# Attention softmax moved to two-bank score tiles, with the PSUM pools of the attention, DSA and FFN phases re-divided

A Trainium2 kernel in Tile, reviewed for correctness before it was run.

## The reference

~~~python
import jax, jax.numpy as jnp
from jax import lax
import numpy as np
D_MODEL = 1024
BATCH = 1
SEQ = 1024
DEPTH = 1
HEAD_DIM = 64
ROPE_DIM = HEAD_DIM // 4
ROPE_THETA = 500000.0
Q_BLOCK = 128
EPS = 1e-6
NEG_INF = -1e30
FORCED_SCORE = 1e6
NSA_HEADS = 8
NSA_KV_HEADS = 2
NSA_GROUP = NSA_HEADS // NSA_KV_HEADS
CMP_LEN = 32
CMP_STRIDE = 16
CMP_HIDDEN = 128
SLC_BLOCK = 64
SLC_TOPN = 8
WINDOW = 512
DSA_HEADS = 8
KV_LORA = 128
NOPE_DIM = HEAD_DIM - ROPE_DIM
IDX_HEADS = 8
IDX_DIM = 64
IDX_TOPK_MAX = 256
D_FF = ((8 * D_MODEL + 3 * 256 - 1) // (3 * 256)) * 256
IN_SPLITS = (NSA_HEADS * HEAD_DIM,) + (NSA_KV_HEADS * HEAD_DIM,) * 6 + (
    3 * NSA_HEADS, DSA_HEADS * HEAD_DIM, KV_LORA, ROPE_DIM, IDX_HEADS * IDX_DIM, IDX_DIM, IDX_HEADS)
IN_WIDTH = sum(IN_SPLITS)
kernel_name = 'hybrid_nsa_dsa_parallel_heads'
def _rms_norm(x, g):
    xf = x.astype(jnp.float32)
    y = xf * lax.rsqrt(jnp.mean(xf * xf, axis=-1, keepdims=True) + EPS)
    return (y * g.astype(jnp.float32)).astype(x.dtype)
def _rope_tables(seq):
    inv_freq = 1.0 / (ROPE_THETA ** (jnp.arange(0, ROPE_DIM, 2, dtype=jnp.float32) / ROPE_DIM))
    ang = jnp.arange(seq, dtype=jnp.float32)[:, None] * inv_freq[None, :]
    return jnp.cos(ang), jnp.sin(ang)
def _rope(x, cos, sin):
    half = ROPE_DIM // 2
    xr = x[..., :ROPE_DIM].astype(jnp.float32)
    x1, x2 = xr[..., :half], xr[..., half:]
    c, s = cos[:, None, :], sin[:, None, :]
    rot = jnp.concatenate([x1 * c - x2 * s, x2 * c + x1 * s], axis=-1)
    return jnp.concatenate([rot.astype(x.dtype), x[..., ROPE_DIM:]], axis=-1)
def _masked_softmax(s, mask):
    s = jnp.where(mask, s.astype(jnp.float32), NEG_INF)
    m = jnp.max(s, axis=-1, keepdims=True)
    e = jnp.where(mask, jnp.exp(s - m), 0.0)
    return e / jnp.maximum(jnp.sum(e, axis=-1, keepdims=True), 1e-30)
def _q_blocks(a):
    b, s = a.shape[:2]
    return jnp.moveaxis(a.reshape((b, s // Q_BLOCK, Q_BLOCK) + a.shape[2:]), 1, 0)
def _from_blocks(o):
    nb, b, tq = o.shape[:3]
    return jnp.moveaxis(o, 0, 1).reshape((b, nb * tq) + o.shape[3:])
def _compress(k, pe, w1, b1, w2, b2):
    b, s, g, dh = k.shape
    n_cmp = (s - CMP_LEN) // CMP_STRIDE + 1
    idx = np.arange(n_cmp)[:, None] * CMP_STRIDE + np.arange(CMP_LEN)[None, :]
    blocks = k[:, idx] + pe[:, None, :]
    flat = jnp.transpose(blocks, (0, 3, 1, 2, 4)).reshape(b, g, n_cmp, CMP_LEN * dh)
    hid = jax.nn.gelu(flat @ w1 + b1)
    return hid @ w2 + b2
def _nsa_group(q, k_cmp, v_cmp, k_slc, v_slc, k_win, v_win, gates, cos, sin,
               cmp_pe, cmp_w1, cmp_b1, cmp_w2, cmp_b2):
    b, s = q.shape[:2]
    g_, r_, dh = NSA_KV_HEADS, NSA_GROUP, HEAD_DIM
    scale = HEAD_DIM ** -0.5
    tpos = jnp.arange(s)
    qg = _rope(q.reshape(b, s, NSA_HEADS, dh), cos, sin).reshape(b, s, g_, r_, dh)
    kc = _compress(_rope(k_cmp.reshape(b, s, g_, dh), cos, sin), cmp_pe[0], cmp_w1[0], cmp_b1[0], cmp_w2[0], cmp_b2[0])
    vc = _compress(v_cmp.reshape(b, s, g_, dh), cmp_pe[1], cmp_w1[1], cmp_b1[1], cmp_w2[1], cmp_b2[1])
    n_cmp = kc.shape[2]
    cmp_end = jnp.arange(n_cmp) * CMP_STRIDE + CMP_LEN - 1
    mask_c = cmp_end[None, :] <= tpos[:, None]
    p_c = _masked_softmax(jnp.einsum('bsgrd,bgnd->bgrsn', qg, kc) * scale, mask_c)
    o_cmp = jnp.einsum('bgrsn,bgnd->bsgrd', p_c.astype(vc.dtype), vc).reshape(b, s, NSA_HEADS, dh)
    n_slc = s // SLC_BLOCK
    ci = np.arange(n_cmp)[:, None] * CMP_STRIDE
    sj = np.arange(n_slc)[None, :] * SLC_BLOCK
    overlap = ((ci < sj + SLC_BLOCK) & (ci + CMP_LEN > sj)).astype(np.float32)
    imp = jnp.einsum('bgrsn,nj->bgsj', p_c, jnp.asarray(overlap))
    blk_t = (tpos // SLC_BLOCK)[:, None]
    j = jnp.arange(n_slc)[None, :]
    visible = j <= blk_t
    forced = (j == 0) | (j == blk_t) | (j == blk_t - 1)
    imp = jnp.where(visible, jnp.where(forced, FORCED_SCORE, imp), -jnp.inf)
    n_sel = min(SLC_TOPN, n_slc)
    _, sel = lax.top_k(imp, n_sel)
    ks_blocks = jnp.transpose(_rope(k_slc.reshape(b, s, g_, dh), cos, sin).reshape(b, n_slc, SLC_BLOCK, g_, dh), (0, 3, 1, 2, 4))
    vs_blocks = jnp.transpose(v_slc.reshape(b, n_slc, SLC_BLOCK, g_, dh), (0, 3, 1, 2, 4))
    pad = ((0, 0), (WINDOW, 0), (0, 0), (0, 0))
    kw = jnp.pad(_rope(k_win.reshape(b, s, g_, dh), cos, sin), pad)
    vw = jnp.pad(v_win.reshape(b, s, g_, dh), pad)
    gather = jax.vmap(jax.vmap(lambda tab, ix: tab[ix]))
    def block_fn(args):
        q_b, sel_b, t0 = args
        sel_b = jnp.transpose(sel_b, (0, 2, 1, 3))
        tq = t0 + jnp.arange(Q_BLOCK)
        kg = gather(ks_blocks, sel_b).reshape(b, g_, Q_BLOCK, n_sel * SLC_BLOCK, dh)
        vg = gather(vs_blocks, sel_b).reshape(b, g_, Q_BLOCK, n_sel * SLC_BLOCK, dh)
        kpos = (sel_b[..., None] * SLC_BLOCK + jnp.arange(SLC_BLOCK)).reshape(b, g_, Q_BLOCK, n_sel * SLC_BLOCK)
        mask_s = (kpos <= tq[None, None, :, None])[:, :, None]
        p_s = _masked_softmax(jnp.einsum('btgrd,bgtkd->bgrtk', q_b, kg) * scale, mask_s)
        o_s = jnp.einsum('bgrtk,bgtkd->btgrd', p_s.astype(vg.dtype), vg)
        kwb = lax.dynamic_slice_in_dim(kw, t0, Q_BLOCK + WINDOW, axis=1)
        vwb = lax.dynamic_slice_in_dim(vw, t0, Q_BLOCK + WINDOW, axis=1)
        wpos = t0 - WINDOW + jnp.arange(Q_BLOCK + WINDOW)
        mask_w = (wpos[None, :] <= tq[:, None]) & (wpos[None, :] > tq[:, None] - WINDOW) & (wpos[None, :] >= 0)
        p_w = _masked_softmax(jnp.einsum('btgrd,bsgd->bgrts', q_b, kwb) * scale, mask_w)
        o_w = jnp.einsum('bgrts,bsgd->btgrd', p_w.astype(vwb.dtype), vwb)
        return o_s, o_w
    starts = jnp.arange(s // Q_BLOCK, dtype=jnp.int32) * Q_BLOCK
    o_s, o_w = lax.map(block_fn, (_q_blocks(qg), _q_blocks(jnp.transpose(sel, (0, 2, 1, 3))), starts))
    o_s = _from_blocks(o_s).reshape(b, s, NSA_HEADS, dh)
    o_w = _from_blocks(o_w).reshape(b, s, NSA_HEADS, dh)
    gt = jax.nn.sigmoid(gates.astype(jnp.float32)).astype(q.dtype).reshape(b, s, 3, NSA_HEADS, 1)
    o = gt[:, :, 0] * o_cmp + gt[:, :, 1] * o_s + gt[:, :, 2] * o_w
    return o.reshape(b, s, NSA_HEADS * dh)
def _dsa_group(q, c_kv, k_rope, q_idx, k_idx, w_idx, cos, sin, g_kv, w_uk, w_uv):
    b, s = q.shape[:2]
    scale = HEAD_DIM ** -0.5
    q = _rope(q.reshape(b, s, DSA_HEADS, HEAD_DIM), cos, sin)
    q_rope, q_nope = q[..., :ROPE_DIM], q[..., ROPE_DIM:]
    c_kv = _rms_norm(c_kv, g_kv)
    k_rope = _rope(k_rope[:, :, None, :], cos, sin)[:, :, 0]
    q_lat = jnp.einsum('bshe,hre->bshr', q_nope, w_uk)
    q_idx = _rope(q_idx.reshape(b, s, IDX_HEADS, IDX_DIM), cos, sin)
    k_idx = _rope(k_idx[:, :, None, :], cos, sin)[:, :, 0]
    w_idx = w_idx.astype(jnp.float32) * (IDX_HEADS ** -0.5 * IDX_DIM ** -0.5)
    k_sel = min(IDX_TOPK_MAX, s // 4)
    spos = jnp.arange(s)
    gather = jax.vmap(lambda tab, ix: tab[ix])
    def block_fn(args):
        ql_b, qr_b, qi_b, wi_b, t0 = args
        tq = t0 + jnp.arange(Q_BLOCK)
        logits = jnp.einsum('bthd,bsd->bths', qi_b, k_idx).astype(jnp.float32)
        score = jnp.einsum('bths,bth->bts', jax.nn.relu(logits), wi_b)
        score = jnp.where(spos[None, None, :] <= tq[None, :, None], score, -jnp.inf)
        _, idx = lax.top_k(score, k_sel)
        cg = gather(c_kv, idx)
        krg = gather(k_rope, idx)
        sc = (jnp.einsum('bthr,btkr->bhtk', ql_b, cg) + jnp.einsum('bthe,btke->bhtk', qr_b, krg)) * scale
        mask = (idx <= tq[None, :, None])[:, None]
        p = _masked_softmax(sc, mask)
        return jnp.einsum('bhtk,btkr->bthr', p.astype(cg.dtype), cg)
    starts = jnp.arange(s // Q_BLOCK, dtype=jnp.int32) * Q_BLOCK
    o_lat = _from_blocks(lax.map(block_fn, (_q_blocks(q_lat), _q_blocks(q_rope), _q_blocks(q_idx), _q_blocks(w_idx), starts)))
    o = jnp.einsum('bshr,hrd->bshd', o_lat, w_uv)
    return o.reshape(b, s, DSA_HEADS * HEAD_DIM)
def _hybrid_mixer(h, cos, sin, w_in, cmp_pe, cmp_w1, cmp_b1, cmp_w2, cmp_b2, g_kv, w_uk, w_uv, w_out):
    proj = h @ w_in
    split_points = [int(v) for v in np.cumsum(IN_SPLITS)[:-1]]
    (nq, nkc, nvc, nks, nvs, nkw, nvw, ngate, dq, dckv, dkr, iq, ik, iw) = jnp.split(proj, split_points, axis=-1)
    o_a = _nsa_group(nq, nkc, nvc, nks, nvs, nkw, nvw, ngate, cos, sin, cmp_pe, cmp_w1, cmp_b1, cmp_w2, cmp_b2)
    o_b = _dsa_group(dq, dckv, dkr, iq, ik, iw, cos, sin, g_kv, w_uk, w_uv)
    return jnp.concatenate([o_a, o_b], axis=-1) @ w_out
def _swiglu(h, w_gate_up, w_down):
    gate, up = jnp.split(h @ w_gate_up, 2, axis=-1)
    return (jax.nn.silu(gate) * up) @ w_down
def setup_inputs(seed: int = 0) -> dict:
    key = jax.random.key(seed)
    ks = jax.random.split(key, 20)
    L = DEPTH
    def nrm(k, shape, scale):
        return jax.random.normal(k, shape, jnp.float32) * scale
    def gain(k, shape):
        return 1.0 + 0.05 * jax.random.normal(k, shape, jnp.float32)
    return {
        'x': nrm(ks[0], (BATCH, SEQ, D_MODEL), 1.0),
        'c': nrm(ks[1], (BATCH, D_MODEL), 1.0),
        'w_ada': nrm(ks[2], (L, D_MODEL, 6 * D_MODEL), 0.5 * D_MODEL ** -0.5),
        'b_ada': nrm(ks[3], (L, 6 * D_MODEL), 0.01),
        'g_pre_mix': gain(ks[4], (L, D_MODEL)),
        'g_post_mix': gain(ks[5], (L, D_MODEL)),
        'g_pre_ffn': gain(ks[6], (L, D_MODEL)),
        'g_post_ffn': gain(ks[7], (L, D_MODEL)),
        'w_in': nrm(ks[8], (L, D_MODEL, IN_WIDTH), D_MODEL ** -0.5),
        'cmp_pe': nrm(ks[9], (L, 2, CMP_LEN, HEAD_DIM), 0.1),
        'cmp_w1': nrm(ks[10], (L, 2, CMP_LEN * HEAD_DIM, CMP_HIDDEN), (CMP_LEN * HEAD_DIM) ** -0.5),
        'cmp_b1': nrm(ks[11], (L, 2, CMP_HIDDEN), 0.01),
        'cmp_w2': nrm(ks[12], (L, 2, CMP_HIDDEN, HEAD_DIM), CMP_HIDDEN ** -0.5),
        'cmp_b2': nrm(ks[13], (L, 2, HEAD_DIM), 0.01),
        'g_kv_norm': gain(ks[14], (L, KV_LORA)),
        'w_uk': nrm(ks[15], (L, DSA_HEADS, KV_LORA, NOPE_DIM), KV_LORA ** -0.5),
        'w_uv': nrm(ks[16], (L, DSA_HEADS, KV_LORA, HEAD_DIM), KV_LORA ** -0.5),
        'w_out': nrm(ks[17], (L, D_MODEL, D_MODEL), D_MODEL ** -0.5),
        'w_gate_up': nrm(ks[18], (L, D_MODEL, 2 * D_FF), D_MODEL ** -0.5),
        'w_down': nrm(ks[19], (L, D_FF, D_MODEL), D_FF ** -0.5),
    }
def reference(x, c, w_ada, b_ada, g_pre_mix, g_post_mix, g_pre_ffn, g_post_ffn, w_in,
              cmp_pe, cmp_w1, cmp_b1, cmp_w2, cmp_b2, g_kv_norm, w_uk, w_uv, w_out,
              w_gate_up, w_down):
    cos, sin = _rope_tables(x.shape[1])
    c_act = jax.nn.silu(c)
    for l in range(DEPTH):
        mod = (c_act @ w_ada[l] + b_ada[l])[:, None, :]
        sh_m, sc_m, ga_m, sh_f, sc_f, ga_f = jnp.split(mod, 6, axis=-1)
        h = _rms_norm(x, g_pre_mix[l]) * (1.0 + sc_m) + sh_m
        y = _hybrid_mixer(h, cos, sin, w_in[l], cmp_pe[l], cmp_w1[l], cmp_b1[l], cmp_w2[l], cmp_b2[l],
                          g_kv_norm[l], w_uk[l], w_uv[l], w_out[l])
        x = x + ga_m * _rms_norm(y, g_post_mix[l])
        h = _rms_norm(x, g_pre_ffn[l]) * (1.0 + sc_f) + sh_f
        x = x + ga_f * _rms_norm(_swiglu(h, w_gate_up[l], w_down[l]), g_post_ffn[l])
    return x
_drawn_inputs = setup_inputs
def setup_inputs(seed=0):
    import zlib
    import numpy as np
    out = dict(_drawn_inputs(seed))
    spreads = {}
    factors = {'b_ada': 3.101,
     'g_pre_mix': 3.084,
     'g_post_mix': 3.546,
     'g_pre_ffn': 2.827,
     'g_post_ffn': 4.129,
     'cmp_pe': 3.236,
     'cmp_b1': 8.0,
     'cmp_b2': 51.084,
     'g_kv_norm': 4.977}
    for name, (base, spread) in spreads.items():
        noise = np.random.default_rng([zlib.crc32(name.encode()), seed]).standard_normal(out[name].shape)
        drawn = base * np.exp(spread * noise) if base else spread * noise
        out[name] = __import__('jax').numpy.asarray(drawn.astype(out[name].dtype))
    for name, factor in factors.items():
        out[name] = (out[name] * factor).astype(out[name].dtype)
    return out
~~~

## The kernel before

This version passed the check below.

Parts that the change does not touch are left out, as marked.

~~~python
import concourse.bass as bass
import concourse.tile as tile
from concourse import mybir
from concourse._compat import with_exitstack
F32 = mybir.dt.float32
F32R = mybir.dt.float32r
BF = mybir.dt.bfloat16
I32 = mybir.dt.int32
AF = mybir.ActivationFunctionType
OP = mybir.AluOpType
AX = mybir.AxisListType
P = 128
SEQ = 1024
NT = SEQ // P
D = 1024
KT = D // P
DFF = 2816
NEG = -1e30
SIGN_TILES = ((2, 1), (6, 1), (7, 1))
VEC_TILES = (3, 3)
EARLY_MASK = 6
AHEAD, AHEAD2 = 2, 3
PRE_PS, ATT_PS, DSA_PS = (4, 2, 2), (3, 4, 1), (2, 3, 3)
TKLOW, ADALOW, OPLOW = 1000, 800, 200
class Stack:
    def __init__(self, tc, side):
        self.tc, self.side, self.open_ = tc, side, []
    def push(self, name):
        p = self.tc.tile_pool(name=name, bufs=1, side=self.side, reuse_waits="tile")
        h = p.__enter__()
        self.open_.append((name, p))
        return h
    def pop(self, name):
        n, p = self.open_.pop()
        assert n == name, (n, name)
        p.__exit__(None, None, None)
@with_exitstack
def hybrid_layer(ctx, tc, x, c, w_ada, b_ada, g_pre_mix, g_post_mix, g_pre_ffn, g_post_ffn, w_in,
                 cmp_pe, cmp_w1, cmp_b1, cmp_w2, cmp_b2, g_kv, w_uk, w_uv, w_out, w_gate_up, w_down,
                 cst, out):
    nc = tc.nc
    V, S, G, PE = nc.vector, nc.scalar, nc.gpsimd, nc.tensor
    L, R = Stack(tc, "left"), Stack(tc, "right")
    R_pad = tc.tile_pool(name="pad", bufs=1, side="right")
    R_pad.__enter__().tile([P, 8], F32, name="pad")
    PS = {}
    def psum_pool(name, s_cols, *bufs):
        if PS:
            PS["cm"].__exit__(None, None, None)
        PS["cm"] = tc.tile_pool(name=name, bufs=1, space=bass.MemoryType.PSUM, reuse_waits="tile")
        PS["p"] = PS["cm"].__enter__()
        PS["w"], PS["b"] = s_cols, bufs
    psum_pool("psumA", 512, *PRE_PS)
    dram = ctx.enter_context(tc.tile_pool(name="dram", bufs=1, space=bass.MemoryType.DRAM))
    def ps_S():
        return PS["p"].tile([P, PS["w"]], F32, name="pS", tag="pS", bufs=PS["b"][0])
    def ps_T():
        return PS["p"].tile([P, 512], F32, name="pT", tag="pT", bufs=PS["b"][1])
    def ps_O():
        return PS["p"].tile([P, 512], F32, name="pO", tag="pO", bufs=PS["b"][2])
# ... lines 61 to 65 left out
    cs = cp.tile([P, 384], F32, name="cs")
    ident = cp.tile([P, P], F32, name="ident")
    ones = cp.tile([P, P], F32, name="ones")
    cpk = cp.tile([P, KT], F32, name="cpk")
# ... lines 70 to 77 left out
    half = cp.tile([P, 4], F32, name="half")
    V.memset(half, -0.5)
    tri2 = cp.tile([P, 256], BF, name="tri2")
# ... lines 81 to 83 left out
    vecT = cp.tile([P, 80], F32, name="vecT")
    A_m = cp.tile([P, KT], F32, name="A_m")
    A_f = cp.tile([P, KT], F32, name="A_f")
    B_m = cp.tile([P, KT], F32, name="B_m")
    B_f = cp.tile([P, KT], F32, name="B_f")
    csil = cp.tile([P, KT], F32, name="csil")
    gkv = cp.tile([P, P], F32, name="gkv")
# ... lines 91 to 97 left out
    def rstd_of(pool, ss, n, name, w=1):
        v = pool.tile([P, w], F32, name=name + "v", bufs=3)
        G.tensor_scalar(v, ss, 1.0 / n, 1e-6, op0=OP.mult, op1=OP.add)
        r = pool.tile([P, w], F32, name=name + "r", bufs=3)
# ... lines 102 to 105 left out
    ckd = dram.tile([SEQ, 192], F32, name="ckd")
    dqd = dram.tile([SEQ, 512], F32, name="dqd")
    mkd = dram.tile([P, 33, P], BF, name="mkd")
    gmd = dram.tile([2, D], F32, name="gmd")
    x2d = dram.tile([SEQ, D], F32, name="x2d")
    yd = dram.tile([SEQ, D], F32, name="yd")
    lg = L.push("lg")
    gates = lg.tile([P, NT, 24], F32, name="gates")
    widx = lg.tile([P, NT, 8], F32, name="widx")
    l3 = L.push("l3")
    sm = L.push("cmp")
    def nslot(shape, name):
        return l3.tile(shape, F32, name=name, tag="nslot")
    hp = R.push("hT")
    hT = [hp.tile([P, KT, SEQ], F32R, name=f"hT{j}") for j in range(2)]
    wp = R.push("wstream")
    st = L.push("start")
    vrow = st.tile([80, P], F32, name="vrow")
    nc.scalar.dma_start(vrow[0:48], rows(b_ada, 0, 48))
    for j, g in enumerate((g_pre_mix, g_pre_ffn, g_post_mix, g_post_ffn)):
        nc.scalar.dma_start(vrow[48 + 8 * j:56 + 8 * j], rows(g, 0, 8))
    ce = st.tile([P, KT], F32, name="ce")
# ... lines 128 to 133 left out
    def load_x(t):
        xt = st.tile([P, D], F32, name="xt", bufs=4)
        nc.sync.dma_start(xt, x[0, t * P:(t + 1) * P, :])
        ss = st.tile([P, 1], F32, name="ss", bufs=3)
# ... lines 138 to 141 left out
    def mod_cols(acc, n):
        pm = ps_S()
        for j in range(n):
            PE.matmul(pm[:, j:j + 1], acc[:, j * P:(j + 1) * P], ones[:, 0:1], start=True, stop=True)
        return pm
    def tr_k(src4, k):
# ... lines 148 to 151 left out
    def norm_T(pool, src4, tg, dst, A, B, nb=2):
        for k in range(KT):
            pt = tr_k(src4, k)
            hf = pool.tile([P, 512], F32, name="hf", bufs=nb)
# ... lines 156 to 159 left out
    xraw = st.tile([P, KT, 512], F32, name="xraw")
    acc0 = st.tile([P, 2048], F32, name="acc0")
    pin = {}
    def mod0(j):
        a = acc0[:, j * 512:(j + 1) * 512]
        for k in range(KT):
            wt = st.tile([P, 512], F32, name="wt", bufs=10)
# ... lines 167 to 201 left out
    scores = l4.tile([P, 33, P], F32, name="scores")
# ... lines 203 to 206 left out
    def load_w_in(cols, elo=G):
        n = sum(b - a for a, b in cols)
        ws = []
        for kh in range(2):
            w = wp.tile([P, 4, 2, 256], F32R, name="wsp", bufs=4)
            for kq in range(2):
                raw = wp.tile([P, 2, 256], F32, name="raw", bufs=2)
                o = 0
                r0 = kh * 512 + kq * 256
                for a, b in cols:
                    nc.sync.dma_start(raw[:, :, o:o + b - a],
# ... lines 218 to 222 left out
        return ws, n
    def mm3(o, lh, ll, rh, rl, first, last):
        PE.matmul(o, lh, rh, start=first, stop=False)
        PE.matmul(o, lh, rl, start=False, stop=False)
        PE.matmul(o, ll, rh, start=False, stop=last)
    def proj(t, wn, alt=False):
        ws, n = wn
        o = ps_S() if alt and t % 2 else ps_O()
        tk = slice(t * P, (t + 1) * P)
        for k in range(KT):
# ... lines 233 to 236 left out
    def rope(xv, nh, t, eng, nt=1):
        t1 = wk.tile([P, P], F32, name="rt1", bufs=1)[:, :nt * nh * 16].rearrange("p (a b e) -> p a b e", a=nt, b=nh)
        t2 = wk.tile([P, P], F32, name="rt2", bufs=1)[:, :nt * nh * 16].rearrange("p (a b e) -> p a b e", a=nt, b=nh)
# ... lines 240 to 244 left out
        eng.tensor_tensor(xv[:, :, :, 0:16], t1, t2, op=OP.add)
    def q_part(c0, hf, put, elo=G, tiles=range(NT), alt=True, after={}):
        wn = load_w_in([(c0 + 256 * hf, c0 + 256 * hf + 256)], elo)
        for t in tiles:
            o = proj(t, wn, alt)
# ... lines 250 to 255 left out
    iqt = big.tile([P, NT, 512], F32, name="iqt", tag="b0")
    KI = big.tile([P, 4, SEQ], F32R, name="KI", tag="b1")
    zero = cp.tile([P, 1], F32, name="zero")
    negc = cp.tile([P, 1], F32, name="negc")
    tkj = [l4.tile([P, 1024], BF, name=f"tk_j{j}") for j in range(2)]
    def ada_acc(sec, acc, wpool, tag, width, bufs, queue):
        for c0 in range(0, D, width):
            for k in range(KT):
                wt = wpool.tile([P, width], F32, name=tag, tag=tag, bufs=bufs)
                queue.dma_start(wt, ada_chunk(k, sec * 1024 + c0, width))
                a = acc[:, c0:c0 + width]
                if k == 0:
                    V.tensor_scalar(a, wt, csil[:, 0:1], None, op0=OP.mult)
                else:
                    V.scalar_tensor_tensor(a, wt, csil[:, k:k + 1], a, op0=OP.mult, op1=OP.add)
    def ada_sum(sec, acc):
# ... lines 272 to 278 left out
        else:
            j = 0 if sec == 2 else 1
            gv = cp.tile([P, 8], F32, name="gv")
# ... lines 282 to 286 left out
    acc4 = ad.tile([P, 1024], F32, name="acc4")
# ... lines 288 to 292 left out
    def group1(tg):
        tt = slice(4 * tg, 4 * tg + 4)
        ss = wk.tile([P, 4], F32, name="ssc", bufs=2)
# ... lines 296 to 313 left out
        for j in range(4):
            c = g1[:, 4 * tg + j, 0:128]
            last = V.scalar_tensor_tensor(c, c, r[:, j:j + 1], gkv, op0=OP.mult, op1=OP.mult)
        nc.scalar.dma_start(ckd[512 * tg:512 * tg + 512, :].rearrange("(t p) e -> p t e", t=4), g1[:, tt, 0:192])
        return last
    def index_keys(tg):
        pki = ps_T()
# ... lines 321 to 324 left out
    group1(0)
    last = group1(1)
    index_keys(0)
    with tc.issue_after(last.ins), low(ADALOW):
        ada_acc(4, acc4, ad, "wt", 1024, 3, nc.sync)
    def make_q(pool, tok4, nb=2):
        pq = ps_T()
        q = pool.tile([P, 4, P], F32R, name="qst", tag="qst", bufs=nb)
# ... lines 333 to 341 left out
    def make_q2(pool, tok4, nb=2):
        q = pool.tile([P, 4, P], F32R, name="qst", tag="qst", bufs=nb)
        hl = pool.tile([P, 4, 2, 64], F32R, name="qhl", tag="qhl", bufs=1)
# ... lines 345 to 351 left out
    def index_scores(i, hg):
# ... lines 353 to 355 left out
        for r in range(4):
            h = hg * 4 + r
            for c0 in range(0, n, 512):
                c1 = min(n, c0 + 512)
                w = c1 - c0
                o = ps_S()
                PE.matmul(o[:, :w], q[:, r, :], KI[:, 0, c0:c1], start=True, stop=False)
                PE.matmul(o[:, :w], q[:, r, :], KI[:, 1, c0:c1], start=False, stop=True)
                rl = wk.tile([P, 512], F32, name="rl", tag="rl", bufs=2)
                S.activation(rl[:, :w], o[:, :w], AF.Relu)
                if h == 0:
                    V.tensor_scalar(sc[:, c0:c1], rl[:, :w], widx[:, i, 0:1], None, op0=OP.mult)
                else:
                    V.scalar_tensor_tensor(sc[:, c0:c1], rl[:, :w], widx[:, i, h:h + 1], sc[:, c0:c1],
                                           op0=OP.mult, op1=OP.add)
        if hg == 1:
            G.tensor_tensor(sc[:, n - P:n], sc[:, n - P:n], tri, op=OP.add)
    for hg in range(2):
        q_part(1960, hg, lambda t: (iqt[:, t, 256 * hg:256 * hg + 256], lambda d: None), V, range(2, NT), False,
               {2: lambda: index_keys(1)} if hg == 0 else {})
        for i in range(2, NT):
# ... lines 377 to 381 left out
    def topk():
        V.memset(zero, 0.0)
        V.memset(negc, NEG)
        def small(s, n):
            t = l4.tile([P, 14 * n], I32, name="tk_" + s, tag="tk_" + s, bufs=1 if s == "v" else len(SIGN_TILES))
# ... lines 387 to 400 left out
        def masks(i0, n, ff, cnt, need, lastp, early=False):
            counts(cnt, i0, n, OP.is_gt, lambda j: ff[:, j:j + 1])
            V.tensor_scalar(need, cnt, -1.0, 256.0, op0=OP.mult, op1=OP.add)
            for j in range(n):
# ... lines 405 to 407 left out
                tj = wk.tile([P, 1024], BF, name="tke", tag="qst", bufs=2) if early else tkj[j % 2]
                V.tensor_scalar(tj[:, :w], score(i), thr, None, op0=OP.is_equal)
                prev = 0.0
                for c0 in range(0, w, 512):
                    c1 = min(w, c0 + 512)
                    eq, sc = tj[:, c0:c1], score(i)[:, c0:c1]
                    if early:
                        pre = wk.tile([P, 512], F32, name="pre", tag="rl", bufs=2)[:, :c1 - c0]
                    else:
                        pre = tkm.tile([P, 512], F32, name="pre", bufs=2)[:, :c1 - c0]
                    V.tensor_tensor_scan(pre, eq, eq, prev, op0=OP.add, op1=OP.bypass)
                    if c1 < w:
                        prev = lastp[:, j:j + 1]
                        V.tensor_copy(prev, pre[:, c1 - c0 - 1:c1 - c0])
                    V.scalar_tensor_tensor(pre, pre, need[:, j:j + 1], eq, op0=OP.is_le, op1=OP.mult)
                    V.scalar_tensor_tensor(pre, sc, thr, pre, op0=OP.is_gt, op1=OP.add)
                    S.activation(eq, pre, AF.Identity, bias=negc, scale=-NEG)
                nc.gpsimd.dma_start(score(i, mkd), tj[:, :w])
        def search_v(i0, n):
# ... lines 427 to 433 left out
            for bit in range(30, -1, -1):
# ... lines 435 to 437 left out
                yield
            yield i0, lambda early=False: masks(i0, n, ff, cnt, need, lastp, early)
        def search_s(i0, n):
            ints, flts = small("s", n)
# ... lines 442 to 473 left out
            V.tensor_tensor(f, w, m, op=OP.bitwise_xor)
            yield i0, lambda early=False: masks(i0, n, ff, cnt, need, lastp, early)
        runs = [search_s(i, n) for i, n in SIGN_TILES]
        runs.insert(2, search_v(*VEC_TILES))
        for _ in range(32):
            last = [next(g) for g in runs]
        for i0, f in last:
            if i0 == EARLY_MASK:
                f(True)
        return [f for i0, f in last if i0 != EARLY_MASK]
    KC = nslot([P, 4, SEQ], "KC")
    G.memset(KC[:, :, 1008:], 0.0)
    wn = load_w_in([(512, 768)])
    for t in range(NT):
        o = proj(t, wn)
        kc = wk.tile([P, 256], F32, name="kc", tag="ev", bufs=2)
# ... lines 490 to 502 left out
    w1 = big.tile([P, 4, SEQ], F32R, name="w1", tag="b1").bitcast(F32)
# ... lines 504 to 508 left out
    kvt = l4b.tile([P, NT, 512], F32, name="kvt")
    for b in range(2):
        wn = load_w_in([(768 + 256 * b, 1024 + 256 * b)])
        for t in range(NT):
            o = proj(t, wn, True)
            S.copy(kvt[:, t, 256 * b:256 * b + 256], o[:, 0:256])
            rope(kvt[:, t:t + 1, b * 256:b * 256 + 128].rearrange("p t (h e) -> p t h e", h=2), 2, t, G)
    KKc = sm.tile([P, 2, 2, 64], F32R, name="KKc")
    VVc = sm.tile([P, 2, P], F32R, name="VVc")
    b1 = sm.tile([P, 2], F32, name="b1")
    b2k = sm.tile([P, 1], F32, name="b2k")
    b2v = sm.tile([P, 64], F32, name="b2v")
    w2 = sm.tile([P, 3, 64], F32, name="w2")
# ... lines 522 to 528 left out
    for kv in range(2):
        pet = sm.tile([16, 2, 64], F32, name="pet", bufs=2)
# ... lines 531 to 533 left out
        S.copy(KC[:, 2 * kv + 1, 1008:1024], pp[:, 0:16])
        ph = ps_S()
        for p in range(16):
            PE.matmul(ph[:, 0:128], w1[:, kv, p, :],
                      KC[:, 2 * kv:2 * kv + 2, p:p + 16 * 63 + 1:16], start=(p == 0), stop=(p == 15))
        hb = sm.tile([P, 1], F32, name="hb", bufs=2)
        V.tensor_tensor(hb, ph[:, 127:128], b1[:, kv:kv + 1], op=OP.add)
        hid2 = sm.tile([P, 2, 2, 64], F32, name="hid", bufs=1)
        for j in range(kv + 1):
            S.activation(hid2[:, :, j, :], ph[:, 0:128].rearrange("p (g n) -> p g n", g=2), AF.Gelu_apprx_tanh, bias=hb)
        po = ps_S()
        if kv == 0:
            PE.matmul(po[:, 0:128], w2[:, 0:2, :].rearrange("p a b -> p (a b)"),
                      hid2[:, :, 0, :], start=True, stop=True)
            kcf = sm.tile([P, 128], F32, name="kcf")
            V.tensor_scalar(kcf, po[:, 0:128], b2k, None, op0=OP.add)
            split(KKc[:, 0].rearrange("p g n -> p (g n)"), KKc[:, 1].rearrange("p g n -> p (g n)"), kcf, V, V)
        else:
            vcf = sm.tile([P, 2, 64], F32, name="vcf")
            for g in range(2):
                PE.matmul(po[:, g * 64:(g + 1) * 64], hid2[:, g].rearrange("p a n -> p (a n)"), w2[:, 2, :],
                          start=True, stop=True)
                V.tensor_tensor(vcf[:, g, :], po[:, g * 64:(g + 1) * 64], b2v, op=OP.add)
            split(VVc[:, :, 0:64], VVc[:, :, 64:128], vcf, V, V)
    b0 = big.tile([P, NT * 512], F32, name="b0t", tag="b0")
# ... lines 559 to 563 left out
    def put_dq(t):
        d = wk.tile([P, 256], F32, name="dqs", tag="ev", bufs=2)
# ... lines 566 to 569 left out
    KK = [big.tile([P, 4, SEQ], F32R, name=f"KK{j}", tag=f"b{j}") for j in range(2)]
# ... lines 571 to 580 left out
    for hf in range(2):
        q_part(0, hf, lambda t: (nqt[:, t, 256 * hf:256 * hf + 256], lambda d: None),
               after={1: lambda: keys(0, hf), 3: lambda: keys(1, hf)})
    R.pop("wk")
    R.pop("wstream")
    R.pop("hT")
    otp = [R.push("OT0")]
    OT = [otp[0].tile([P, 4, SEQ], F32, name="OT0", tag="o")]
    rK = R.push("nsaK")
    wmask = rK.tile([P, 640], BF, name="wmask")
    maskc = rK.tile([P, NT, 64], BF, name="maskc")
    mask01 = rK.tile([P, 1, 64], BF, name="mask01")
    trir = rK.tile([P, P], F32R, name="trir")
    identr = rK.tile([P, P], F32R, name="identr")
    G.tensor_copy(identr, ident)
    G.tensor_copy(trir, tri)
    G.memset(maskc, 0.0)
    G.affine_select(maskc, maskc, pattern=[[P, NT], [-16, 64]], compare_op=OP.is_ge, fill=NEG, base=-31,
                    channel_multiplier=1)
    G.memset(mask01, 1.0)
    G.affine_select(mask01[:, 0], mask01[:, 0], pattern=[[-16, 64]], compare_op=OP.is_ge, fill=0.0, base=-31,
                    channel_multiplier=1)
    G.memset(wmask[:, 0:512], 0.0)
    G.tensor_copy(wmask[:, 512:], tri)
    G.affine_select(wmask[:, :128], wmask[:, :128], pattern=[[1, P]], compare_op=OP.is_gt, fill=NEG, base=0,
                    channel_multiplier=-1)
    VV = rK.tile([P, NT, 4, P], F32R, name="VV")
    at = R.push("att")
    psum_pool("psumB", 512, *ATT_PS)
    def softmax_head(p_, q, kh, kl, n, mask, stat, r, diag=False):
        for j, c0 in enumerate(range(0, n, 512)):
            c1 = min(n, c0 + 512)
            s = ps_S()
            PE.matmul(s[:, :c1 - c0], q, kh[:, c0:c1], start=True, stop=False)
            di = diag and c1 == n
            PE.matmul(s[:, :c1 - c0], q, kl[:, c0:c1], start=False, stop=not di)
            if di:
                PE.matmul(s[:, c1 - c0 - P:c1 - c0], identr, trir, start=False, stop=True)
            out_, in_, mk_ = p_[:, c0:c1], s[:, :c1 - c0], mask(c0, c1)
            if diag:
                out_, in_ = (a.rearrange("p (b e) -> p b e", e=64) for a in (out_, in_))
            last = V.tensor_tensor_reduce(out_, in_, mk_, -0.125, 3e38, OP.add, OP.min, stat[:, 3 * j, r:r + 1])
        if n > 512:
            V.tensor_tensor(stat[:, 0, r:r + 1], stat[:, 0, r:r + 1], stat[:, 3, r:r + 1], op=OP.min)
        S.activation(p_, p_, AF.Exp, bias=stat[:, 0, r:r + 1], scale=-1.0, accum_out=stat[:, 1, r:r + 1])
        return last
    def inv_sum(stat, eng):
        eng.tensor_scalar(stat[:, 1, :], stat[:, 1, :], 1e-30, None, op0=OP.max)
        V.reciprocal(stat[:, 2, :], stat[:, 1, :])
    def pT_split(pool, src, n_rows=P, width=512, nb=3):
        hl = pool.tile([P, 2, 512], F32R, name="ptl", bufs=nb)
        S.copy(hl[:n_rows, 0, :width], src[:n_rows, :width])
        V.tensor_tensor(hl[:n_rows, 1, :width], src[:n_rows, :width], hl[:n_rows, 0, :width].bitcast(F32),
                        op=OP.subtract)
        return hl
    CM = {}
    def cmp_tile(i):
        qs = [(make_q2 if i else make_q)(at, nqt[:, i, g * 256:(g + 1) * 256], 4) for g in range(2)]
        s = ps_T()
        for h in range(8):
            d = s[:, h * 64:(h + 1) * 64]
            for j in range(2):
                PE.matmul(d, qs[h // 4][:, h % 4, :], KKc[:, j, h // 4, :], start=(j == 0), stop=(j == 1))
        sv = s.rearrange("p (h n) -> p h n", h=8)
        e = at.tile([P, 8, 64], F32, name="ce", bufs=2)
        st8 = at.tile([P, 4, 8], F32, name="st8", bufs=2)
        V.tensor_tensor(e, sv, maskc[:, i:i + 1, :].to_broadcast([P, 8, 64]), op=OP.add)
        V.tensor_reduce(st8[:, 0, :], e, AX.X, OP.max)
        G.tensor_tensor(e, e, st8[:, 0, :, None].to_broadcast([P, 8, 64]), op=OP.subtract)
        S.activation(e, e, AF.Exp, scale=0.125)
        if i == 0:
            G.tensor_tensor(e, e, mask01.to_broadcast([P, 8, 64]), op=OP.mult)
# ... lines 653 to 659 left out
        if i >= 4:
            im = at.tile([P, 2, 64], F32, name="imh", bufs=2)
# ... lines 662 to 665 left out
            ib = at.tile([P, 2, 16], F32, name="imb", bufs=2)
# ... lines 667 to 670 left out
            m8 = at.tile([P, 2, 8], F32, name="m8", bufs=2)
            mr = at.tile([P, 2, 16], F32, name="mr", bufs=2)
            masks = []
            for g in range(2):
                V.max(m8[:, g, :], ib[:, g, :])
                V.match_replace(mr[:, g, :], m8[:, g, :], ib[:, g, :], -3e38)
            V.tensor_scalar(mr, mr, -2e38, NEG, op0=OP.is_gt, op1=OP.mult)
            masks = mr
            G.tensor_tensor(e, e, gates[:, i, 0:8, None].to_broadcast([P, 8, 64]), op=OP.mult)
        CM[i] = (qs, e, masks)
    OA = {}
    class NsaUnit:
# ... lines 683 to 687 left out
        def head(self):
# ... lines 689 to 691 left out
            if sel:
                mask = lambda a, b: masks[:, g, a // 64:b // 64, None].to_broadcast([P, (b - a) // 64, 64])
            else:
                mk_ = wmask[:, max(0, 512 - P * i):]
                mask = lambda a, b: mk_[:, a:b]
            w = 1024 if self.br == 1 else 640
            self.p4 = at.tile([P, 4, w], F32, name=f"p4_{self.br}", bufs=2)
            stat = at.tile([P, 4, 4], F32, name="stat", bufs=4)
            for r in range(4):
                last = softmax_head(self.p4[:, r, :n], qs[g][:, r, :], KK[0][:, self.ty, self.k0 * P:],
                             KK[1][:, self.ty, self.k0 * P:], n, mask, stat, r, sel)
            if self.br == 1:
                self.eh = at.tile([P, 4, 2, 64], F32R, name="ceh", bufs=2)
                split(self.eh[:, :, 0, :], self.eh[:, :, 1, :], CM[i][1][:, 4 * g:4 * g + 4, :], S, G)
            inv_sum(stat, V if i < 4 else G)
            c0 = self.br * 8 + 4 * g
            for r in range(4):
                G.tensor_scalar(self.p4[:, r, :n], self.p4[:, r, :n], stat[:, 2, r:r + 1],
                                gates[:, i, c0 + r:c0 + r + 1], op0=OP.mult, op1=OP.mult)
            return last
        def tail(self):
            i, g = self.i, self.g
# ... lines 714 to 716 left out
            for k in range(self.nk):
# ... lines 718 to 722 left out
                hl = pT_split(atp, pt)
                PE.matmul(o, v, hl[:, 0, :], start=st0, stop=False)
                PE.matmul(o, v, hl[:, 1, :], start=False, stop=False)
            if self.br == 1:
                pt = ps_T()
# ... lines 728 to 730 left out
                hl = atp.tile([P, 2, 512], F32R, name="ptl", bufs=3)
                V.tensor_copy(hl[:, 0, :], pt)
                PE.matmul(o, VVc[:, g, :], hl[:, 0, :], start=False, stop=True)
                tt = at.tile([64, 2, 512], F32, name="oev", bufs=1)
                S.copy(tt[:, 0, :], o[0:64])
# ... lines 736 to 744 left out
        for b in range(2):
            split(VV[:, :, 2 * b:2 * b + 2, 0:64], VV[:, :, 2 * b:2 * b + 2, 64:128],
                  kvt.rearrange("p t (b s e) -> p t b s e", b=2, s=4)[:, :, b, 2:4, :], S, V)
    L.pop("l4b")
    tkm = L.push("tkm")
    atp = R.push("attp")
    first = units[0].head()
    for u in units[1:AHEAD]:
        u.head()
    for n_, u in enumerate(units):
        if n_ % 4 == 1 and n_ // 4 + 1 < NT:
            cmp_tile(n_ // 4 + 1)
        if n_ + AHEAD < len(units):
            units[n_ + AHEAD].head()
        u.tail()
        if 6 <= n_ < 6 + len(topk_masks):
            with tc.issue_after(first.ins):
                topk_masks[n_ - 6]()
    R.pop("attp")
    R.pop("att")
    R.pop("nsaK")
    L.pop("tkm")
    L.pop("l4")
    L.pop("big")
    L.pop("cmp")
    L.pop("l3")
    otp.append(R.push("OT1"))
    OT.append(otp[1].tile([P, 4, SEQ], F32, name="OT1", tag="o"))
    psum_pool("psumB2", 512, *DSA_PS)
    P2 = {}
    for name in ("hi", "b1", "b2", "b3", "cm", "lo"):
        P2[name] = R.push("dsa_" + name)
    TAG2 = {"WOh": ("hi", [P, 4, 2, 512], F32R, 1), "ptl": ("hi", [P, 2, 512], F32R, 3),
            "VD": ("hi", [P, 4, P], F32R, 9), "p4d1": ("hi", [P, 4, 1024], F32, 2),
            "rawo0": ("hi", [P, 512], F32, 1), "rawo1": ("hi", [P, 512], F32, 1),
            "ohl": ("hi", [P, 2, 4, P], F32R, 1), "oev": ("hi", [P, 512], F32, 2),
            "statd": ("hi", [P, 4, 4], F32, 8),
            "krT": ("b1", [P, SEQ], F32R, 1), "cT": ("b1", [P, 2, SEQ], F32R, 1),
            "KH": ("b1", [P, 2, SEQ], F32R, 2), "p4d0": ("b2", [P, 4, 512], F32, 2),
            "mk": ("b3", [P, 33, P], BF, 1), "qst2": ("b3", [P, 4, P], F32R, 4),
            "dqp": ("cm", [P, NT, P], F32, 1),
            "ukr": ("lo", [P, 8, 48], F32, 1), "uvr": ("lo", [P, 8, 64], F32, 1),
            "UV": ("lo", [P, 2, 8, 64], F32R, 1), "E16": ("lo", [P, 2, 64], F32R, 1),
            "UK": ("lo", [P, 2, 2, 64], F32R, 2)}
    def t2(name):
        pool, shape, dt, n = TAG2[name]
        return P2[pool].tile(shape, dt, name=name, bufs=n)
    for name in TAG2:
        t2(name)
    ukr, uvr, UV, E16, krT, cT, mk = (t2(n) for n in ("ukr", "uvr", "UV", "E16", "krT", "cT", "mk"))
    cks = P2["b1"].tile([P, 2, SEQ], F32, name="ckt", tag="KH", bufs=2).rearrange("p a b -> p (a b)")
    ckt = [cks[:, 768 * tg:768 * tg + 768].rearrange("p (a b) -> p a b", a=4) for tg in range(2)]
    nc.sync.dma_start(mk, mkd)
    nc.sync.dma_start(uvr, w_uv[0].rearrange("h r e -> r h e"))
    nc.sync.dma_start(ukr, w_uk[0].rearrange("h r e -> r h e"))
    split(UV[:, 0], UV[:, 1], uvr, S, V)
    V.memset(E16.bitcast(F32), 0.0)
# ... lines 802 to 816 left out
    VD = {}
    def values(hg):
        for t in range(NT):
            o = ps_O() if hg else ps_O()
            tk_ = slice(t * P, (t + 1) * P)
            u = [UV[:, j, 4 * hg:4 * hg + 4].rearrange("p h e -> p (h e)") for j in range(2)]
            mm3(o[:, 0:256], cT[:, 0, tk_], cT[:, 1, tk_], u[0], u[1], True, True)
            v = t2("VD")
            split(v[:, :, 0:64], v[:, :, 64:128], o[:, 0:256].rearrange("p (h e) -> p h e", h=4), S, V)
# ... lines 826 to 846 left out
    def dsa_pre(h):
# ... lines 848 to 850 left out
        UK = t2("UK")
# ... lines 852 to 855 left out
        KH = t2("KH")
        for tg in range(2):
            d = slice(tg * 512, (tg + 1) * 512)
            o = ps_O()
            PE.matmul(o, E16.rearrange("p a b -> p (a b)"), krT[:, d], start=True, stop=False)
            mm3(o, uh[0], uh[1], cT[:, 0, d], cT[:, 1, d], False, True)
            split(KH[:, 0, d], KH[:, 1, d], o, S, V)
        qs = []
# ... lines 864 to 875 left out
    DP = {}
    class DsaUnit:
        def __init__(self, h, tg):
            self.h, self.tg = h, tg
        def head(self):
            h, tg = self.h, self.tg
            if h not in DP:
                DP[h] = dsa_pre(h)
            KH, qs = DP[h]
            self.p4 = t2(f"p4d{tg}")
            stat = t2("statd")
            for j in range(4):
                i = 4 * tg + j
                n = (i + 1) * P
                mk_ = tri2[:, 128 - P * i:] if i < 2 else score(i, mk)
                mask = lambda a, b: mk_[:, a:b]
                softmax_head(self.p4[:, j, :n], qs[tg][:, j, :], KH[:, 0, :], KH[:, 1, :], n, mask, stat, j)
            inv_sum(stat, G)
            for j in range(4):
                n = (4 * tg + j + 1) * P
                G.tensor_scalar(self.p4[:, j, :n], self.p4[:, j, :n], stat[:, 2, j:j + 1], 1.0, op0=OP.mult, op1=OP.mult)
        def tail(self):
            h, tg = self.h, self.tg
            o = ps_O()
            nk = 4 * tg + 4
            for k in range(nk):
                j0 = max(0, k - 4 * tg)
                w = (4 - j0) * P
                pt = ps_T()
                for j in range(j0, 4):
                    PE.transpose(pt[:, (j - j0) * P:(j - j0 + 1) * P], self.p4[:, j, k * P:(k + 1) * P], ident)
                hl = pT_split(P2["hi"], pt, P, w)
                PE.matmul(o[:, 512 - w:], VD[h // 4, k][:, h % 4, :], hl[:, 0, :w], start=(k == 0), stop=False)
                PE.matmul(o[:, 512 - w:], VD[h // 4, k][:, h % 4, :], hl[:, 1, :w], start=False, stop=(k == nk - 1))
            t0 = t2("oev")[0:64]
            S.copy(t0, o[64:128])
            V.tensor_tensor(OT[1][64 * (h % 2):64 * (h % 2) + 64, h // 2, tg * 512:(tg + 1) * 512], o[0:64], t0,
                            op=OP.add)
    units = [DsaUnit(h, tg) for h in range(8) for tg in range(2)]
    for u in units[:AHEAD2]:
        u.head()
    for n_, u in enumerate(units):
        if n_ + AHEAD2 < len(units):
            units[n_ + AHEAD2].head()
        u.tail()
        if n_ == 7:
            values(1)
        with low(OPLOW):
            out_half(n_ // 8, n_ % 8)
    for name in ("lo", "cm", "b3", "b2", "b1", "hi"):
        R.pop("dsa_" + name)
    KH_ = KT // 2
    lpad = L.push("lpad")
    lpad.tile([P, 48], F32, name="lpad")
    fraw, fsum = L.push("fraw"), L.push("fsum")
    fab = [L.push("fab0"), None]
    op_ = L.push("outp")
    h2p = R.push("h2")
    def block(pool, tag):
        return pool.tile([P, KH_, 2, 512], F32R, name="hb" + tag, tag=tag)
    def space(tag):
        return h2p.tile([P, 4096], F32, name="sp" + tag, tag=tag)
    WO = [space("s1").bitcast(F32R), space("s2").bitcast(F32R)]
    WO = [w.rearrange("p (k j d) -> p k j d", k=2, j=2) for w in WO]
    sp3, sp4 = space("s3"), space("s4")
    rawo = sp3[:, 0:2048].rearrange("p (b d) -> p b d", b=4)
    G_m = op_.tile([P, D], F32, name="G_m")
    for k in range(4):
        for j in range(2):
            raw = rawo[:, (2 * k + j) % 4, :]
            d = slice(j * 512, (j + 1) * 512)
            nc.sync.dma_start(raw, w_out[0, 512 + k * P:640 + k * P, d])
            split(WO[k // 2][:, k % 2, 0, d], WO[k // 2][:, k % 2, 1, d], raw, S, V if k % 2 else G)
    nc.gpsimd.dma_start(G_m, bcast(gmd, 0, D))
    x2s = []
    HB = op_.tile([P, KT, 512], F32, name="HB")
    B11 = block(otp[0], "o")
    B21 = block(h2p, "s0")
    def mod(dst, k, pt):
        S.activation(dst, pt, AF.Identity, bias=B_f[:, k:k + 1], scale=A_f[:, k:k + 1])
    for t in range(NT):
# ... lines 957 to 959 left out
        xt = op_.tile([P, D], F32, name="xt2", bufs=5)
        nc.sync.dma_start(xt, x[0, tk_, :])
        ohl = sp4[:, 1024 * (t % 2):1024 * (t % 2) + 1024].bitcast(F32R).rearrange("p (j k q) -> p j k q", j=2, k=4)
        split(ohl[:, 0], ohl[:, 1], OT[1][:, :, tk_], S, V)
        y = [ps_S(), ps_O()]
        for k in range(4):
            for j in range(2):
# ... lines 967 to 969 left out
        ss = op_.tile([P, 5], F32, name="ss2", bufs=3)
        for j in range(2):
            d = slice(j * 512, (j + 1) * 512)
            V.tensor_tensor(yt[:, d], yt[:, d], y[j], op=OP.add)
            S.activation(y[j], yt[:, d], AF.Square, accum_out=ss[:, 2 + j:3 + j])
            if not j:
                G.tensor_scalar(ss[:, 4:5], ss[:, 2:3], 1.0 / D, 1e-6, op0=OP.mult, op1=OP.add)
            e = V if j and t % 2 == 0 else G
            e.tensor_tensor(yt[:, d], yt[:, d], G_m[:, d], op=OP.mult)
        G.tensor_scalar(ss[:, 0:1], ss[:, 3:4], 1.0 / D, ss[:, 4:5], op0=OP.mult, op1=OP.add)
        r = op_.tile([P, 1], F32, name="ryr", bufs=3)
# ... lines 981 to 994 left out
    for k in range(KH_):
        tm = [op_.tile([P, 512], F32, name=f"tm{j}") for j in range(6)]
# ... lines 997 to 1006 left out
    NF = DFF // P
    actd = dram.tile([NF, P, SEQ], F32, name="actd")
    fab[1] = L.push("fab1")
    fca = L.push("fca")
    FAB = (4, 6)
    HBK = {"1": B11, "2": B21, "3": B22, "4": T4, "5": T1, "6": T2, "7": T3}
# ... lines 1013 to 1015 left out
    def sources(f):
        r = {}
        for u in range(2):
            for h in range(2):
                r[u, h] = fraw.tile([P, KH_, P], F32, name="rawg", bufs=7)
                nc.sync.dma_start(r[u, h], w_gate_up[0, h * 512:(h + 1) * 512, u * DFF + f * P:u * DFF + (f + 1) * P]
                                  .rearrange("(a p) n -> p a n", a=KH_))
        s1, s2, s3, s4 = (fsum.tile([P, KH_, P], F32, name=f"sw{j}") for j in range(4))
# ... lines 1024 to 1028 left out
    def prepare(n):
        if n >= len(order):
            return
        f, w = order[n]
        if f not in srcs:
            srcs[f] = sources(f)
        b = int(n % sum(FAB) >= FAB[0])
        blk = fab[b].tile([P, 2, KH_, P], F32R, name="wgu", bufs=FAB[b])
        split(blk[:, 0], blk[:, 1], srcs[f][w], S, V)
        blks[n] = blk
    def product(bank, n, w):
        blk, hb = blks.pop(n), HBK[w]
        for k in range(KH_):
            for a, b in ((0, 0), (0, 1), (1, 0)):
                PE.matmul(bank, blk[:, a, k, :], hb[:, k, b, :], start=w in "165" and k + a + b == 0,
                          stop=k == KH_ - 1 and a == 1, skip_group_check=True)
    def half_t(name, nb):
        return fca.tile([P, 512], F32, name=name, bufs=nb)
    st_ = {}
    LOOK = 8
    for n in range(LOOK):
        prepare(n)
    for n, (f, w) in enumerate(order):
        prepare(n + LOOK)
        q = st_.setdefault(f, {})
        if w == "1":
            q["X"] = ps_S()
            product(q["X"], n, w)
            q["p1"] = half_t("p1", 3)
            S.copy(q["p1"], q["X"])
        elif w == "2":
            product(q["X"], n, w)
            q["act"] = fca.tile([P, SEQ], F32, name="act", bufs=3)
# ... lines 1062 to 1086 left out
        if w == "3" and f == 3:
            acc5 = fca.tile([P, D], F32, name="act", bufs=3)
# ... lines 1089 to 1097 left out
    LAST = 6
# ... lines 1099 to 1102 left out
    G_f = df.tile([P, D], F32, name="G_f")
    nc.gpsimd.dma_start(G_f, bcast(gmd, D, D))
    for tg in range(2):
        y = [ps_S(), ps_S(), ps_T(), ps_T(), ps_T(), ps_O(), ps_O(), ps_O()]
        ops = []
        for f in range(NF):
            wr = dr.tile([P, D], F32, name="wdr", bufs=3)
            nc.sync.dma_start(wr, w_down[0, f * P:(f + 1) * P, :])
            ar = dr.tile([P, 512], F32, name="adr", bufs=3)
            nc.sync.dma_start(ar, actd[f][:, tg * 512:(tg + 1) * 512])
            wd = dw.tile([P, 2, D], F32R, name="wd", bufs=LAST + 2)
# ... lines 1114 to 1116 left out
            ac = da.tile([P, 2, 512], F32R, name="ac", bufs=LAST + 2)
# ... lines 1118 to 1127 left out
        for j in range(4):
# ... lines 1129 to 1131 left out
            ss = df.tile([P, 4], F32, name="ss3", bufs=3)
            yh = df.tile([P, D], F32, name="yh", bufs=2)
            xt = df.tile([P, D], F32, name="xt3", bufs=3)
            nc.scalar.dma_start(xt, x2d[tk_, :])
            for h in range(2):
                d = slice(h * 512, (h + 1) * 512)
                jk = df.tile([P, 512], F32, name="jk", bufs=2)
# ... lines 1139 to 1142 left out
            r = df.tile([P, 1], F32, name="rfr", bufs=3)
# ... lines 1144 to 1155 left out
_INS = ['x', 'c', 'w_ada', 'b_ada', 'g_pre_mix', 'g_post_mix', 'g_pre_ffn', 'g_post_ffn', 'w_in',
        'cmp_pe', 'cmp_w1', 'cmp_b1', 'cmp_w2', 'cmp_b2', 'g_kv_norm', 'w_uk', 'w_uv', 'w_out',
        'w_gate_up', 'w_down']
_OUTS = [((1, 1024, 1024), 'float32')]
# ... lines 1160 to 1175 left out
def kernel(**inputs):
# ... lines 1177 to 1179 left out
    from concourse.bass_utils import run_bass_kernel_spmd as _run
    nc = _bacc.Bacc("TRN2", target_bir_lowering=False, num_devices=1)
    arrays, args = {}, []
    for name in _INS + ["cst"]:
        a = constants() if name == "cst" else _np.ascontiguousarray(inputs[name])
        arrays[f"in_{name}_dram"] = a
        args.append(nc.dram_tensor(f"in_{name}_dram", a.shape, _mybir.dt.from_np(a.dtype), kind="ExternalInput").ap())
    for i, (shape, dtype) in enumerate(_OUTS):
        dt = _mybir.dt.from_np(_np.dtype(dtype))
        args.append(nc.dram_tensor(f"out_{i}_dram", shape, dt, kind="ExternalOutput").ap())
    with tile.TileContext(nc, schedule_with_timeline_sim=True) as tc:
        hybrid_layer(tc, *args)
    r = _run(nc, [arrays], core_ids=[0])
    return r.results[0]["out_0_dram"]
~~~

## The change

The change makes each attention head's scores live in one 1024-column PSUM tile. The mask, scale and row minimum then take a single `tensor_tensor_reduce`, where rows longer than 512 used to need two plus a combining `min`. The PSUM pools of the two attention phases are re-divided to pay for the wider score tile. A new `psumC` pool restores the 512-column layout for the output projection and FFN. The aim is fewer VectorE instructions per head with the same arithmetic.

~~~diff
--- before.py
+++ after.py
@@ -19,9 +19,9 @@
 SIGN_TILES = ((2, 1), (6, 1), (7, 1))
 VEC_TILES = (3, 3)
 EARLY_MASK = 6
 AHEAD, AHEAD2 = 2, 3
-PRE_PS, ATT_PS, DSA_PS = (4, 2, 2), (3, 4, 1), (2, 3, 3)
+PRE_PS, ATT_PS, DSA_PS, FFN_PS = (4, 2, 2), (2, 3, 1), (2, 2, 2), (2, 3, 3)
 TKLOW, ADALOW, OPLOW = 1000, 800, 200
 class Stack:
     def __init__(self, tc, side):
         self.tc, self.side, self.open_ = tc, side, []
@@ -605,24 +605,22 @@
     G.affine_select(wmask[:, :128], wmask[:, :128], pattern=[[1, P]], compare_op=OP.is_gt, fill=NEG, base=0,
                     channel_multiplier=-1)
     VV = rK.tile([P, NT, 4, P], F32R, name="VV")
     at = R.push("att")
-    psum_pool("psumB", 512, *ATT_PS)
+    psum_pool("psumB", 1024, *ATT_PS)
     def softmax_head(p_, q, kh, kl, n, mask, stat, r, diag=False):
-        for j, c0 in enumerate(range(0, n, 512)):
+        s = ps_S()
+        for c0 in range(0, n, 512):
             c1 = min(n, c0 + 512)
-            s = ps_S()
-            PE.matmul(s[:, :c1 - c0], q, kh[:, c0:c1], start=True, stop=False)
+            PE.matmul(s[:, c0:c1], q, kh[:, c0:c1], start=True, stop=False)
             di = diag and c1 == n
-            PE.matmul(s[:, :c1 - c0], q, kl[:, c0:c1], start=False, stop=not di)
+            PE.matmul(s[:, c0:c1], q, kl[:, c0:c1], start=False, stop=not di)
             if di:
-                PE.matmul(s[:, c1 - c0 - P:c1 - c0], identr, trir, start=False, stop=True)
-            out_, in_, mk_ = p_[:, c0:c1], s[:, :c1 - c0], mask(c0, c1)
-            if diag:
-                out_, in_ = (a.rearrange("p (b e) -> p b e", e=64) for a in (out_, in_))
-            last = V.tensor_tensor_reduce(out_, in_, mk_, -0.125, 3e38, OP.add, OP.min, stat[:, 3 * j, r:r + 1])
-        if n > 512:
-            V.tensor_tensor(stat[:, 0, r:r + 1], stat[:, 0, r:r + 1], stat[:, 3, r:r + 1], op=OP.min)
+                PE.matmul(s[:, c1 - P:c1], identr, trir, start=False, stop=True)
+        out_, in_ = p_, s[:, :n]
+        if diag:
+            out_, in_ = (a.rearrange("p (b e) -> p b e", e=64) for a in (out_, in_))
+        last = V.tensor_tensor_reduce(out_, in_, mask(0, n), -0.125, 3e38, OP.add, OP.min, stat[:, 0, r:r + 1])
         S.activation(p_, p_, AF.Exp, bias=stat[:, 0, r:r + 1], scale=-1.0, accum_out=stat[:, 1, r:r + 1])
         return last
     def inv_sum(stat, eng):
         eng.tensor_scalar(stat[:, 1, :], stat[:, 1, :], 1e-30, None, op0=OP.max)
@@ -769,9 +767,9 @@
     L.pop("cmp")
     L.pop("l3")
     otp.append(R.push("OT1"))
     OT.append(otp[1].tile([P, 4, SEQ], F32, name="OT1", tag="o"))
-    psum_pool("psumB2", 512, *DSA_PS)
+    psum_pool("psumB2", 1024, *DSA_PS)
     P2 = {}
     for name in ("hi", "b1", "b2", "b3", "cm", "lo"):
         P2[name] = R.push("dsa_" + name)
     TAG2 = {"WOh": ("hi", [P, 4, 2, 512], F32R, 1), "ptl": ("hi", [P, 2, 512], F32R, 3),
@@ -924,8 +922,9 @@
             out_half(n_ // 8, n_ % 8)
     for name in ("lo", "cm", "b3", "b2", "b1", "hi"):
         R.pop("dsa_" + name)
     KH_ = KT // 2
+    psum_pool("psumC", 512, *FFN_PS)
     lpad = L.push("lpad")
     lpad.tile([P, 48], F32, name="lpad")
     fraw, fsum = L.push("fraw"), L.push("fsum")
     fab = [L.push("fab0"), None]
~~~

## The check

The check is the build for the chip, then a run in the instruction-level simulator with its race detector on. The run must end, and the outputs must be finite and agree with the reference within bounds. The ways it can end:

A. it passes
B. a data race: two accesses to the same memory (SBUF, PSUM or DRAM) that nothing orders, a PSUM bank conflict among them
C. a semaphore race: a wait that different increments can meet, or an increment or clear that is not ordered with a wait and can change what the wait sees
D. deadlock or hang: instructions wait on each other for ever, whether the build finds the cycle, the simulator stops, or the run times out
E. NaN or inf turns up in an output or on the way
F. wrong values: finite, but they differ from the reference by more than the check allows
G. a read of memory that was never written or still holds another tile's data, or an access out of bounds
H. the build refuses the kernel: no space, an operand or instruction that the hardware rules do not allow, or a check of the builder such as low-precision accumulation
I. the chip stops the program with an error

## The review, before the run

**PSUM space.** A `pS` tile of 1024 fp32 takes 4 KiB, or two banks.
- `psumB` needs 2·2 + 3 + 1 = 8 banks.
- `psumB2` needs 2·2 + 2 + 2 = 8.
- `psumC` needs 2 + 3 + 3 = 8.

All three fit exactly.

**Matmuls and banks.** `for c0 in range(0, n, 512)` gives chunks [0,512) and [512,n), with n at most 1024 (640 for the window branch). Each `s[:, c0:c1]` starts on a bank boundary and stays in one bank. The second chunk's `start=True` clears the written-bits of the second bank only, so the first chunk's sum survives. The Trainium skill's PSUM page gives that zero region as one bank times the quadrants written. The diagonal matmul writes `s[:, c1 - P:c1]`, inside the last chunk, whose bits are already set. This equals the old `c1 - c0 - P` offset plus c0.

**Vector read.** The single reduce reads `s[:, :n]` across two banks. The skill's advanced-details page says trn2 can read several PSUM banks in one instruction. There is one PSUM input and one SBUF mask. Only the n written columns are read, so a short row never touches the unwritten tail.

**Shapes.**
- Selected branch: `p_` and `s[:, :n]` become [P, n/64, 64], and the mask broadcasts to [P, n/64, 64] with a=0, b=n.
- Window branch: for i<4, `wmask[:, 512 - P*i:]` has 128(i+1) columns, which equals n. From i=4 both are 640.
- DSA: `tri2[:, 128 - P*i:]` supplies 128 and 256 columns for i=0 and 1. `score(i, mk)` was already sliced up to n.
- `p4d0` holds 512 columns and tg=0 reaches n=512. `p4d1` holds 1024.

**Numerics.** `min` is exact, and the seed 3e38 and scale -0.125 are unchanged. One reduction over n gives the same value as two joined by `min`. `stat[:, 0]` feeds the Exp bias as before. `stat[:, 3]` simply goes unused.

**Ordering.** Tile orders PE writes, the Vector read and slot reuse. `last` is still a Vector instruction, so `tc.issue_after(first.ins)` keeps its meaning.

**Slots and deadlock.**
- `softmax_head` now holds one `pS` at a time against two slots.
- NSA `pT` drops from 4 to 3. The visible users (query transposes in `make_q`, `cmp_tile` scores, transposes in `tail`) each hold one while working.
- DSA `pO` drops from 3 to 2. `tail` holds one across its k loop; `dsa_pre` and `values` hold one briefly in code order.
- `values(1)` may hold a `pO` while waiting for a `VD` slot. Those slots are freed by tails 0..7, whose `pO` tiles come earlier in code order, so no cycle forms.
- With first writes per tag in code order, a program that fits when run in sequence cannot lock up here.

**Pool swaps.** `psumB` slots cover two old `psumA` tiles each, and `psumC` splits the old pairs. `reuse_waits="tile"` must wait on each overlapped tile, as the differently sized SBUF pools already require. `psumC` opens after the last DSA `tail` and `out_half`, and no visible PSUM tile is carried over.

**Later phases.** `y = [ps_S(), ps_O()]`, `S.copy(q["p1"], q["X"])` and the eight-bank down projection need 512-column `pS`. `FFN_PS` restores exactly the previous (2, 3, 3). `mod_cols` slices its tile, so either width suits it.

**Least trusted place.** This is the unshown code that runs while `pS` is 1024 wide, above all in the DSA phase: the setup of `cT` and `krT`, `out_half`, and the query part of `dsa_pre`. A whole `ps_S()` tile used there against a 512-column operand would be refused at build. Three `pT` or `pO` tiles held at once there would exhaust the two slots. The visible DSA helpers use `ps_O` and `ps_T`. The explicit return to 512 for the FFN suggests the other `ps_S` users were considered.

Chances: A 0.81, B 0.02, C 0.01, D 0.04, E 0.01, F 0.02, G 0.02, H 0.06, I 0.01.

Forecast: A.

## The result

The version passed the check. It also gave the right result on a Trainium2 chip.

## Which parts matter

Each of these was run through the same check:

- the change without its part at lines 609 to 624 (from `psum_pool("psumB", 512, *ATT_PS)`) of the kernel before: passed the check
- the change without its part at lines 773 to 773 (from `psum_pool("psumB2", 512, *DSA_PS)`) of the kernel before: was refused by the build ("IndexError: slice (Some(512), Some(640), None) for dimension 1 is out of range [0, 512] for [128, 512] /   line 1190, in kernel: hybrid_layer(tc, *args) /   line 914, in hybrid_layer: u.head()")
- the change without its part at lines 928 to 928 (from `lpad = L.push("lpad")`) of the kernel before: was refused by the build ("AssertionError: matmul output free dimension mismatch: expected 512 (rhs free dimension), but got 1024 /   line 1189, in kernel: hybrid_layer(tc, *args) /   line 966, in hybrid_layer: mm3(y[j], ohl[:, 0, k, :], ohl[:, 1, k, :], WO[k // 2][:, k % 2, 0, d], WO[k // 2][:, k % 2, 1, d],")

## Why

The change touches three things that must agree: the width of a `pS` tile, the columns `softmax_head` addresses in it, and the pool in force when each user takes a tile. The version and two of its leave-one-out runs show that they do.

**Space.** At 1024 fp32 columns a `pS` tile takes two 2 KiB banks. `psumB` is 2·2+3+1, `psumB2` is 2·2+2+2 and `psumC` is 2+3+3, each eight banks. Keeping the old counts (3, 4, 1) at the new width would ask for 11 (not run).

**DSA width.** The new head needs the wide pool as soon as n exceeds 512. Left at 512, the build stopped with "slice (Some(512), Some(640), None) for dimension 1 is out of range [0, 512] for [128, 512]". It arose from `u.head()` in the loop over `units[:AHEAD2]`. Unit 0 is h=0, tg=0, whose rows end at n=512. Unit 1 is h=0, tg=1, whose first row has i=4 and n=640.

**FFN width.** `y = [ps_S(), ps_O()]` passes whole tiles to `mm3` against 512-column operands. Without `psum_pool("psumC", 512, *FFN_PS)` the build refused with "expected 512 (rhs free dimension), but got 1024". The trace had by then run through the whole DSA phase, so no earlier user tripped over the width.

The counts matter as well. The down projection takes two `pS`, three `pT` and three `pO` tiles in one list, which is what (2, 3, 3) supplies. With two `pT` slots the third tile would need a slot while two others are still in that list (not run).

**Accumulation.** Each chunk writes `s[:, c0:c1]` with c0 of 0 or 512, so each matmul stays in one bank. The second chunk's `start=True` clears written-bits in the second bank only. The diagonal add moved to `s[:, c1 - P:c1]`. The old offset `c1 - c0 - P`, kept in the wide tile, would have put it in the first bank for rows over 512 (not run).

**Reduction.** One `tensor_tensor_reduce` covers `s[:, :n]` and never reads the unwritten tail. The minimum over n columns equals the `min` of two partial minima, so `stat[:, 0]` feeds the Exp bias unchanged.

**Part that is optional.** Without its part at lines 609 to 624, `psumB` stays 512 wide and the old two-chunk head also serves DSA in the wide pool. That run passed. The new head is therefore not needed to pass the check, and a 1024-column tile also serves a user that fills only 512.

**Ordering.** Tile inserts the waits between the matmuls, the reduce and the reuse of each slot, and every PSUM pool opened by `psum_pool` has `reuse_waits="tile"`. The full version passed with the race detector on.

Not settled: how much slack the smaller `pT` and `pO` counts leave, and whether the kernel became faster.

## On a chip

The version also gave the right result on a Trainium2 chip, so the two-bank Vector read works there for these shapes. That fits the Trainium skill's "Advanced Engine Details and Errata" page, which says trn2 can read several PSUM banks in one instruction. Nothing shown measures the time on the chip.

## The review in hindsight

The forecast was right. The deciding steps were the bank sums of eight for all three pools and the walk through each chunk: "Each `s[:, c0:c1]` starts on a bank boundary and stays in one bank." The review also saw that a whole `ps_S()` tile against a 512-column operand "would be refused at build", which is the refusal the run without `psumC` gave.

Two statements were looser than the rest. "a program that fits when run in sequence cannot lock up here" rests on the program fitting in sequence, which the review had checked only in the visible lines. "`psumB` slots cover two old `psumA` tiles each" holds at most for the `pS` slots, since `pT` and `pO` remain one bank wide. Neither changed the outcome.

## What to carry to other kernels

When a shared PSUM tile changes width, list every user of that tag in each phase. Slices that fit both widths stay in range, slices past a narrower tile are refused, and whole-tile matmul outputs must equal the operand's column count. Recount the banks of the pools open at one time against eight, and restore the old width before the first user that passes whole tiles. When chunks move from separate tiles into one wide tile, keep each matmul inside one bank and rebase every offset that was relative to the chunk.
